# A change to a kernel

A Trainium2 kernel in Tile. Each change is traced through the code before it is run; then its result is given, and at the end why.

## The inputs

From the reference program:

~~~python
D_MODEL = 1024
BATCH = 1
SEQ = 512
DEPTH = 2
CHUNK = 64
N_META = 16
N_A_LAYERS = DEPTH // 2
N_B_LAYERS = DEPTH - N_A_LAYERS
D_RNN = 3 * D_MODEL // 2
N_LRU_BLOCKS = 16
LRU_BLOCK = D_RNN // N_LRU_BLOCKS
LRU_C = 8.0
CONV_A_WIDTH = 4
N_FOX_HEADS = 16
FOX_HEAD_DIM = D_MODEL // N_FOX_HEADS
Q_BLOCK = 128
D_FF = ((8 * D_MODEL // 3 + 255) // 256) * 256
CONV_F_WIDTH = 3
DN_ALPHA = (2 * DEPTH) ** 0.25
DN_BETA = (8 * DEPTH) ** -0.25
LN_EPS = 1e-5
kernel_name = "yoco_rglru_fox_convffn_deepnorm"
_drawn_inputs = setup_inputs
def setup_inputs(seed: int = 0) -> dict:
    key = jax.random.key(seed)
    ks = jax.random.split(key, 24)
    f32 = jnp.float32
    d = D_MODEL
    def nrm(k, shape, scale):
        return jax.random.normal(k, shape, f32) * scale
    u = jax.random.uniform(ks[9], (N_A_LAYERS, D_RNN), f32, 0.9, 0.999)
    a0 = u ** (1.0 / LRU_C)
    lam = jnp.log(a0) - jnp.log1p(-a0)
    kv_w = jnp.concatenate([
        nrm(ks[11], (d, d), d ** -0.5),
        nrm(ks[12], (d, d), d ** -0.5 * DN_BETA),
        nrm(ks[13], (d, N_FOX_HEADS), d ** -0.5),
    ], axis=1)
    return {
        "x": nrm(ks[0], (BATCH, SEQ, d), 1.0),
        "meta": nrm(ks[1], (N_META, d), 1.0),
        "a_w_in": nrm(ks[2], (N_A_LAYERS, d, 2 * D_RNN), d ** -0.5),
        "a_conv_w": nrm(ks[3], (N_A_LAYERS, CONV_A_WIDTH, D_RNN), CONV_A_WIDTH ** -0.5),
        "a_conv_b": nrm(ks[4], (N_A_LAYERS, D_RNN), 0.02),
        "a_w_r": nrm(ks[5], (N_A_LAYERS, N_LRU_BLOCKS, LRU_BLOCK, LRU_BLOCK), LRU_BLOCK ** -0.5),
        "a_b_r": nrm(ks[6], (N_A_LAYERS, D_RNN), 0.02),
        "a_w_i": nrm(ks[7], (N_A_LAYERS, N_LRU_BLOCKS, LRU_BLOCK, LRU_BLOCK), LRU_BLOCK ** -0.5),
        "a_b_i": nrm(ks[8], (N_A_LAYERS, D_RNN), 0.02),
        "a_lambda": lam,
        "a_w_out": nrm(ks[10], (N_A_LAYERS, D_RNN, d), D_RNN ** -0.5 * DN_BETA),
        "kv_w": kv_w,
        "kv_f_b": jax.random.uniform(ks[14], (N_FOX_HEADS,), f32, 1.0, 4.0),
        "b_w_in": nrm(ks[15], (N_B_LAYERS, d, 2 * d), d ** -0.5),
        "b_w_out": nrm(ks[16], (N_B_LAYERS, d, d), d ** -0.5 * DN_BETA),
        "f_w_in": nrm(ks[17], (DEPTH, d, 2 * D_FF), d ** -0.5),
        "f_conv_w": nrm(ks[18], (DEPTH, CONV_F_WIDTH, 2 * D_FF), CONV_F_WIDTH ** -0.5),
        "f_conv_b": nrm(ks[19], (DEPTH, 2 * D_FF), 0.02),
        "f_w_out": nrm(ks[20], (DEPTH, D_FF, d), D_FF ** -0.5 * DN_BETA),
        "ln1_g": 1.0 + nrm(ks[21], (DEPTH, d), 0.02),
        "ln1_b": nrm(ks[22], (DEPTH, d), 0.02),
        "ln2_g": 1.0 + nrm(ks[23], (DEPTH, d), 0.02),
        "ln2_b": nrm(jax.random.fold_in(key, 99), (DEPTH, d), 0.02),
    }
def setup_inputs(seed=0):
    import zlib
    import numpy as np
    out = dict(_drawn_inputs(seed))
    spreads = {}
    factors = {'a_b_r': 64.0,
     'a_b_i': 58.895,
     'kv_f_b': 166.704,
     'f_conv_b': 6.282,
     'kv_w': 3.006,
     'b_w_in': 4.486,
     'b_w_out': 3.584}
    for name, (base, spread) in spreads.items():
        noise = np.random.default_rng([zlib.crc32(name.encode()), seed]).standard_normal(out[name].shape)
        drawn = base * np.exp(spread * noise) if base else spread * noise
        out[name] = __import__('jax').numpy.asarray(drawn.astype(out[name].dtype))
    for name, factor in factors.items():
        out[name] = (out[name] * factor).astype(out[name].dtype)
    return out
~~~

## The kernel

This version passes the check below. Parts that the changes do not touch are left out, as marked.

~~~python
import math
from contextlib import ExitStack
import concourse.bass as bass
import concourse.tile as tile
from concourse import mybir
from concourse._compat import with_exitstack
F32 = mybir.dt.float32
F32R = mybir.dt.float32r
AF = mybir.ActivationFunctionType
ALU = mybir.AluOpType
AX = mybir.AxisListType
D, SEQ, META = 1024, 512, 16
T = SEQ + META
RNN, FF, HEADS, HD = 1536, 2816, 16, 64
KD, KR, KF = D // 128, RNN // 128, FF // 128
ALPHA = 4.0 ** 0.25
EPS = 1e-5
PAD = 4
SLOT = PAD + T
NG, NL = 45, 3
AHEAD, EARLY, URGENT = 50, 200, 200
BEFORE = "g0 g0 g1 g1"
SUMMED = "p1 p1"
STARTED = "p1 p1 v1"
PLAN = [
    "v1 v1 v1", "v1 p2 p2 p2", "p2 g2 g2", "p3 p3 p3 p3", "g3 g3 g4", "p4 p4 p4 p4", "v2 v2 v2 v2", "v2 g4 p5 p5",
    "p5 p5 g5 g5", "p6 p6 p6 p6", "v3 v3 v3 v3", "v3 p7 p7 p7", "p7 g6 g6 g7", "g7 e e e", "e e e e", "e e e"]
LRU_W = 960
LRU_AT = {"00": 0, "11": 128, "22": 256, "2": 384, "1": 416, "mid": 544, "12": 672, "10": 704, "mid lo": 832}
P_ACW, P_ACB, P_BR, P_BI, P_LAM = 0, 48, 60, 72, 84
P_FC = 96
P_LN = P_FC + 2 * 4 * 44
NPRM = P_LN + 2 * 4 * 8
class Slot:
    def __init__(self, ap):
        self.f, self.r = ap.bitcast(F32), ap.bitcast(F32R)
class Memory:
    def __init__(self, pool, n, name):
        self.pool, self.idle, self.count, self.name = pool, list(range(n)), 0, name
    def take(self, dtype):
        p = Place()
        p.owner, p.i = self, self.idle.pop(0)
        self.count += 1
        p.ap = self.pool.tile([128, 2 * SLOT], dtype, tag=f"{self.name}{p.i}", bufs=1, name=f"{self.name}_{self.count}")
        p.slots = [Slot(p.ap[:, :SLOT]), Slot(p.ap[:, SLOT:])]
        return p
class Place:
    def __getitem__(self, j):
        return self.slots[j]
    def free(self):
        self.owner.idle.append(self.i)
@with_exitstack
def trunk(ctx: ExitStack, tc: tile.TileContext, d, out):
    nc = tc.nc
    const = ctx.enter_context(tc.tile_pool(name="const", bufs=1))
    psum = ctx.enter_context(tc.tile_pool(name="psum", bufs=1, space=bass.MemoryType.PSUM))
    mem, loads = Memory(const, NG, "g"), Memory(const, NL, "l")
    turn, reserved = [0], set()
    def fresh_bank(i):
        return psum.tile([128, 512], F32, tag=f"b{i}", bufs=1, name="bank")
    def bank():
        while turn[0] % 8 in reserved:
            turn[0] += 1
        turn[0] += 1
        return fresh_bank((turn[0] - 1) % 8)
    prm = const.tile([128, NPRM], F32, name="prm")
    cst = const.tile([128, 272], F32, name="cst")
    small = const.tile([128, 176], F32, name="small")
    ones = const.tile([128, 128], F32, name="ones")
    fb = const.tile([128, HEADS], F32, name="fb")
    ident, tri = cst[:, 0:128], cst[:, 128:256]
    eps = small[:, 36:37]
    def col(i):
        return prm[:, i:i + 1]
    line, late = [None], [None]
    def kept(x, engine):
        if line[0]:
            tc.stamp_issue_order_token(x.ins, line[0] + engine)
        return x
    def tt(eng, o, a, b, op):
        return kept(eng.tensor_tensor(o, a, b, op=op), "v" if eng is nc.vector else "p")
    def stt(o, a, s, b, op0, op1):
        return kept(nc.vector.scalar_tensor_tensor(o, in0=a, scalar=s, in1=b, op0=op0, op1=op1), "v")
    def act(o, i, f, order=None, **k):
        x = nc.scalar.activation(o, i, f, **k)
        if order:
            tc.stamp_issue_order_token(x.ins, order)
            return x
        return kept(x, "a")
    def in_line(f):
        def run(*a, **k):
            line[0] = "norm"
            x = f(*a, **k)
            line[0] = None
            return x
        return run
    class Weights:
        def __init__(self, ap, per=8, width=128):
            self.ap, self.per, self.width = ap, per, width
            self.live = {}
        def get(self, i):
            n = i // self.per
            if n not in self.live:
                w = self.per * self.width
                raw, hi, lo = loads.take(F32), mem.take(F32R), mem.take(F32R)
                with tc.high_priority(EARLY):
                    nc.sync.dma_start(raw.ap[:, :w], self.ap[n])
                with tc.high_priority(AHEAD):
                    line[0] = late[0]
                    kept(nc.scalar.copy(hi.ap[:, :w], raw.ap[:, :w]), "a")
                    tt(nc.vector, lo.ap[:, :w], raw.ap[:, :w], hi.ap[:, :w].bitcast(F32), ALU.subtract)
                    line[0] = None
                raw.free()
                self.live[n] = hi, lo
            hi, lo = self.live[n]
            s = slice((i % self.per) * self.width, (i % self.per + 1) * self.width)
            return hi.ap[:, s], lo.ap[:, s]
        def ahead(self, n):
            for i in range(n):
                self.get(i * self.per)
        def drop(self, upto):
            for n in sorted(self.live):
                if (n + 1) * self.per <= upto:
                    for p in self.live.pop(n):
                        p.free()
    def mm(ps, w, x, first, last):
        nc.tensor.matmul(ps, lhsT=w, rhs=x, start=first, stop=last)
    def turned(ps, x):
        nc.tensor.transpose(ps, x, ident[:x.shape[0], :x.shape[0]])
    def project(ps, W, base, xs, cols, n=None, k0=0, between={}):
        n = n or len(xs)
        for k, x in enumerate(xs, k0):
            if k in between:
                between[k]()
            wh, wl = W.get(base + k)
            xh, xl = x[0].r[:, cols], x[1].r[:, cols]
            mm(ps, wh, xh, k == 0, False)
            mm(ps, wh, xl, False, False)
            mm(ps, wl, xh, False, k == n - 1)
    def project_all(units, xs, between={}):
        n = len(xs)
        for k, x in enumerate(xs):
            if k in between:
                between[k]()
            for ps, W, base, cols in units:
                project(ps, W, base, [x], cols, n, k)
    def split(p, src, cols, rows=slice(0, 128), func=AF.Copy, **k):
        act(p[0].r[rows, cols], src, AF.Copy)
        tt(nc.vector, p[1].r[rows, cols], src, p[0].f[rows, cols], ALU.subtract)
    def split_half(p, src, cols):
        act(p[0].r[:, cols], src, AF.Copy, scale=0.5)
        stt(p[1].r[:, cols], src, 0.5, p[0].f[:, cols], ALU.mult, ALU.subtract)
    def tok(a, n):
        return slice(PAD + a, PAD + a + n)
    A = slice(PAD, SLOT)
# ... lines 156 to 159 left out
    for _ in range(11):
        nc.tensor.matmul(warm[:, 0:128], lhsT=ones, rhs=ones, start=True, stop=True)
    xs, x32 = [], [mem.take(F32) for _ in range(KD // 2)]
    W_rec0, W_rec = Weights(d["w_rec0"], per=3), Weights(d["w_rec"])
    for k in range(KD):
        p = mem.take(F32R)
        for s in (p[0], p[1]):
            nc.gpsimd.memset(s.f[:, :PAD], 0.0)
        xs.append(p)
    for k in range(KD):
        w = x32[k // 2][k % 2].f[:, A]
        with tc.high_priority(EARLY):
            nc.sync.dma_start(w, d["x"][k])
        W_rec0.get(3 * k)
        with tc.high_priority(AHEAD):
            split(xs[k], w, A)
        if k == 3:
            nc.sync.dma_start(prm, d["prm"])
    def log1p_series(o, e, t1, t2):
        nc.vector.tensor_scalar(t1, e, 2.0, None, op0=ALU.add)
        nc.vector.reciprocal(t2, t1)
        tt(nc.vector, t1, e, t2, ALU.mult)
        tt(nc.vector, t2, t1, t1, ALU.mult)
        nc.vector.tensor_scalar(o, t2, 1.0 / 15.0, None, op0=ALU.mult)
        for n in (13, 11, 9, 7, 5, 3):
            stt(o, o, 1.0 / n, t2, ALU.add, ALU.mult)
        stt(o, o, 1.0, t1, ALU.add, ALU.mult)
        nc.vector.tensor_scalar(o, o, 2.0, None, op0=ALU.mult)
    m8, p4 = small[:, 0:12], small[:, 12:24]
    def decay_rates():
        lam = prm[:, P_LAM:P_LAM + KR]
        w0, w1, w2, w3 = (small[:, 40 + 12 * i:52 + 12 * i] for i in range(4))
        act(w0, lam, AF.Abs)
        act(w0, w0, AF.Exp, scale=-1.0)
        log1p_series(w3, w0, w1, w2)
        nc.vector.tensor_scalar(w1, lam, -1.0, 0.0, op0=ALU.mult, op1=ALU.max)
        tt(nc.vector, w1, w1, w3, ALU.add)
        nc.vector.tensor_scalar(m8, w1, -8.0, None, op0=ALU.mult)
        nc.vector.tensor_scalar(p4, w1, 4.0, None, op0=ALU.mult)
        nc.sync.dma_start(cst, d["cst"])
        nc.sync.dma_start(fb, d["fb"])
    class Norm:
        def __init__(self, old, old32, halves, layer, which, tail, keep=True, last=False):
            self.old, self.old32, self.halves, self.tail, self.keep, self.last = old, old32, halves, tail, keep, last
            self.base = P_LN + (layer * 4 + which * 2) * 8
            self.rp, self.banks = None, {}
        def r(self, m, c):
            return self.rp[m // 2][m % 2].f[:, c]
        def add(self, m, h, ps, first, final):
            t0, n = self.halves[h]
            c = tok(t0, n)
            if self.rp is None:
                self.rp = self.old32 or [mem.take(F32) for _ in range(KD // 2)]
            r = self.r(m, c)
            early = KD - self.tail
            if final and m >= early:
                in_line(self.late)(m, h, c, ps[:, :n])
                return
            if first and self.old32:
                stt(r, self.old32[m // 2][m % 2].f[:, c], ALPHA, ps[:, :n], ALU.mult, ALU.add)
            elif first:
                hi, lo = self.old[m].slots
                stt(r, lo.f[:, c], ALPHA, ps[:, :n], ALU.mult, ALU.add)
                stt(r, hi.f[:, c], ALPHA, r, ALU.mult, ALU.add)
            else:
                tt(nc.vector, r, r, ps[:, :n], ALU.add)
            if not final:
                return
            if m == 0 and h == 0:
                self.S, self.Q, self.X = mem.take(F32), mem.take(F32), mem.take(F32)
            S, s = self.S[0].f[:, c], self.S[1].f[:, c]
            if m == 1:
                tt(nc.gpsimd, S, self.r(0, c), r, ALU.add)
            elif 1 < m < early:
                tt(nc.vector if m == early - 1 else nc.gpsimd, S, S, r, ALU.add)
        def late(self, m, h, c, ps):
            r, S = self.r(m, c), self.S[0].f[:, c]
            tt(nc.vector, r, r, ps, ALU.add)
            tt(nc.vector, S, S, r, ALU.add)
            self.square(m, h, c)
        @in_line
        def center(self, h, first):
            t0, n = self.halves[h]
            c = tok(t0, n)
            early = KD - self.tail
            S, s = self.S[0].f[:, c], self.S[1].f[:, c]
            mean = bank()[:, :n]
            mm(mean, ones, S, True, True)
            act(s, mean, AF.Copy, scale=KD / early)
            stt(S, s, -float(early), S, ALU.mult, ALU.add)
            for k in range(early):
                tt(nc.vector, self.r(k, c), self.r(k, c), s, ALU.subtract)
                self.square(k, h, c)
            for k in range(early, KD):
                r = self.r(k, c)
                if not first:
                    tt(nc.vector, r, r, s, ALU.subtract)
                elif self.old32:
                    stt(r, self.old32[k // 2][k % 2].f[:, c], ALPHA, s, ALU.mult, ALU.subtract)
                else:
                    hi, lo = self.old[k].slots
                    stt(r, lo.f[:, c], ALPHA, s, ALU.mult, ALU.subtract)
                    stt(r, hi.f[:, c], ALPHA, r, ALU.mult, ALU.add)
            act(small[:, 38:39], self.X[1].f[:, c.start:c.start + 1], AF.Sqrt)
        def square(self, m, h, c):
            r, q = self.r(m, c), self.Q[0].f[:, c]
            e = nc.vector if m >= KD - self.tail else nc.gpsimd
            if m == 0:
                act(q, r, AF.Square)
            else:
                x = (self.X[0], self.X[1], self.Q[1])[m % 3].f[:, c]
                act(x, r, AF.Square)
                tt(e, q, q, x, ALU.add)
        def places(self, h):
            n = self.halves[h][1]
            blocks = -(-n // 128)
            w = -(-n // blocks // 32) * 32
            return w, [min(i * w, n - w) for i in range(blocks)]
        def its_bank(self, i, h):
            if h == 0:
                b = bank()
                self.banks[i] = (turn[0] - 1) % 8
                return b
            return fresh_bank(self.banks[i])
        @in_line
        def measure(self, h):
            t0 = self.halves[h][0]
            w, at = self.places(h)
            B = len(at)
            self.shift = self.its_bank(0, h)
            ps = self.shift[:, 496:]
            for q, src in enumerate((self.S[0], self.Q[0])):
                for i, o in enumerate(at):
                    mm(ps[:w, 4 * q + i:4 * q + i + 1], src.f[:, PAD + t0 + o:PAD + t0 + o + w], ones[:, 0:1], True, True)
            few = small[:, 144 + 16 * h:160 + 16 * h]
            sh, v = few[:w, 0:B], few[:w, 4:4 + B]
            kept(nc.vector.tensor_copy(sh, ps[:w, 0:B]), "v")
            tt(nc.vector, v, sh, sh, ALU.mult)
            tt(nc.vector, v, ps[:w, 4:4 + B], v, ALU.subtract)
            act(v, v, AF.Sqrt, bias=eps[:w])
            self.v = v
        open = None
        def spread(self, h, new):
            chunk = in_line(self.chunk)
            yield in_line(self.begin)(h)
            for m in range(KD):
                yield chunk(h, m, new)
            yield in_line(self.lows)()
        def begin(self, h):
            t0, n = self.halves[h]
            c = tok(t0, n)
            w, at = self.places(h)
            kept(nc.vector.reciprocal(self.v, self.v), "v")
            few = small[:, 144 + 16 * h:160 + 16 * h]
            self.rstd = self.its_bank(1, h)
            for o, x in ((self.shift, few[:w, 0:4]), (self.rstd, few[:w, 4:8])):
                for i, a in enumerate(at):
                    mm(o[:, a:a + w], x[:, i:i + 1].broadcast_to([w, 128]), ident[:w, :w], True, True)
            s = self.S[1].f[:, c]
            act(s, self.shift[:, :n], AF.Copy)
            act(self.Q[0].f[:, c], self.rstd[:, :n], AF.Copy)
            for m in range(KD):
                r = self.r(m, c)
                if m < 3:
                    tt(nc.vector, r, r, self.shift[:, :n], ALU.subtract)
                else:
                    tt(nc.gpsimd, r, r, s, ALU.subtract)
        def chunk(self, h, m, new):
            t0, n = self.halves[h]
            c = tok(t0, n)
            r = self.r(m, c)
            g, b = col(self.base + m), col(self.base + 8 + m)
            stt(r, r, g, self.rstd[:, :n] if m < 2 else self.Q[0].f[:, c], ALU.mult, ALU.mult)
            if self.last:
                act(r, r, AF.Identity, bias=b)
                nc.sync.dma_start(out[m][:, t0 - META:t0 - META + n], r)
                return
            p = new[m]
            act(p[0].r[:, c], r, AF.Identity, bias=b)
            self.lows()
            self.open = p[1].r[:, c], r, b, p[0].f[:, c], ALU.add, ALU.subtract
        def lows(self):
            if self.open:
                stt(*self.open)
            self.open = None
        def residual(self):
            for h, (t0, n) in enumerate(self.halves):
                for m in range(KD):
                    r = self.r(m, tok(t0, n))
                    nc.gpsimd.tensor_scalar(r, r, 1.0, col(self.base + 8 + m), op0=ALU.mult, op1=ALU.add)
        def fresh(self):
            new = []
            for m in range(KD):
                p = mem.take(F32R)
                for s in p.slots:
                    nc.gpsimd.memset(s.f[:, :PAD], 0.0)
                new.append(p)
            return new
        def close(self):
            keep = self.keep
            if keep:
                self.residual()
            for p in ([] if keep else self.rp) + [self.S, self.Q, self.X]:
                p.free()
            return self.rp if keep else None
    def out_unit(W, base, ins, norm, m, h, first, final, held={}, between={}, get=bank):
        K = len(ins)
        t0, n = norm.halves[h]
        if (m, h) in held:
            ps, k, b = held[m, h]
            reserved.remove(b)
        else:
            ps, k = get(), 0
        project(ps[:, :n], W, base + m * K, ins[k:], tok(t0, n), K, k, between)
        norm.add(m, h, ps, first, final)
        if h == 1:
            W.drop(base + (m + 1) * K)
    def out_hold(W, base, ins, K, norm, m, h):
        t0, w = norm.halves[h]
        ps = bank()
        reserved.add((turn[0] - 1) % 8)
        project(ps[:, :w], W, base + m * K, ins, tok(t0, w), K)
        return ps, len(ins), (turn[0] - 1) % 8
    def out_last(W, base, ins, norm, first, following, held={}, tail=None):
        cut = KD - norm.tail
        for m in range(cut):
            for h in range(2):
                out_unit(W, base, ins, norm, m, h, first and not tail, True, held)
        for V, n in following:
            V.ahead(n)
        norm.center(0, first)
        W, base, ins = tail or (W, base, ins)
        K = len(ins)
        for m in range(cut, KD):
            with tc.high_priority(URGENT):
                out_unit(W, base, ins, norm, m, 0, first, True, held)
            if m == cut:
                norm.center(1, first)
        norm.new = new = None if norm.last else norm.fresh()
        norm.steps = [norm.spread(i, new) for i in range(2)]
        def step(n):
            for _ in range(n):
                next(norm.steps[0])
        hooks = {cut: {K-1: lambda: norm.measure(0)}, cut + 1: {3: lambda: step(1), K - 1: lambda: step(2)}}
        for m in range(cut, KD):
            with tc.high_priority(URGENT):
                out_unit(W, base, ins, norm, m, 1, first, True, {}, hooks.get(m, {}))
                if m > cut and m < KD - 1:
                    step(1)
        for p in ins + (norm.old if first and not norm.old32 else []):
            p.free()
        if norm.last:
            with tc.high_priority(URGENT):
                for _ in norm.steps[0]:
                    pass
                norm.measure(1)
                for _ in norm.steps[1]:
                    pass
        return new
    def rest(norm):
        first, second = norm.steps
        def before(k):
            late[0] = 'norm'
            with tc.high_priority(URGENT):
                for _ in range(3 if k == 0 else 1):
                    next(first, None)
                if k == 1:
                    norm.measure(1)
                if k >= 5:
                    for _ in range(3 if k < KD - 1 else KD + 1):
                        next(second, None)
        return {k: lambda k=k: before(k) for k in range(KD)}
    HALVES = [(0, 272), (272, 256)]
    NEED = [(14, 258), (272, 256)]
    used = {}
    def gbank(first, n):
        used[first] = used.get(first, -1) + 1
        return fresh_bank(first + used[first] % n)
    W_lru, W_gate = Weights(d["w_lru"], per=1, width=LRU_W), Weights(d["w_gate"])
    xc, ax, stacks = [], [], {}
    def stack(g):
        x0, x1, x2 = xc[3 * g:3 * g + 3]
        p, e = mem.take(F32R), mem.take(F32R)
        first, second, ends = p[0], p[1], e[0]
        f0, f1, f2 = (ax[3 * g + i][1].f for i in range(3))
        stacks[g] = p, e
        def high(o, to, x, of):
            nc.gpsimd.tensor_scalar(o.r[to, A], x[of, A], 1.0, 0.0, op0=ALU.mult, op1=ALU.add)
        def low(o, to, p, x, of):
            tt(nc.vector, o.r[to, A], x[of, A], p[0].f[of, A], ALU.subtract)
        r = [slice(32 * i, 32 * i + 32) for i in range(4)]
        top, bottom = slice(0, 64), slice(64, 128)
        high(ends, r[3], f0, r[3])
        low(ends, r[2], x0, f0, r[3])
        high(first, top, f1, top)
        low(first, bottom, x1, f1, top)
        high(second, bottom, f1, bottom)
        low(second, top, x1, f1, bottom)
        high(ends, r[0], f2, r[0])
        low(ends, r[1], x2, f2, r[0])
    def recurrent_in(g):
        first = {}
        if g == 0:
            for k in range(KD):
                for m in range(3):
                    for t0, n in HALVES:
                        if k == 0:
                            first[m, t0] = fresh_bank(len(first))
                        project(first[m, t0][:, :n + 4], W_rec0, 3 * k + m - k, xs[k:k + 1], slice(t0, t0 + n + 4), KD, k)
            W_rec0.drop(3 * KD)
        for m in range(3 * g, 3 * g + 3):
# ... lines 471 to 529 left out
    def gate_project(m):
        q = ax[m]
        for t0, n in HALVES:
            ps = gbank(0, 4)
            c = tok(t0, n)
            project(ps[:, :n], W_gate, m * KD, xs, c)
            if m < KR - 3:
                nc.vector.tensor_copy(q[0].f[:, c], ps[:, :n])
            else:
                act(q[0].f[:, c], ps[:, :n], AF.Gelu_apprx_tanh, order="lru")
        W_gate.drop((m + 1) * KD)
    def gate_finish(m):
        q, p = ax[m], mem.take(F32R)
        if m < KR - 3:
            act(q[0].f[:, A], q[0].f[:, A], AF.Gelu_apprx_tanh, order="lru")
        tt(nc.vector, q[1].f[:, A], q[0].f[:, A], q[1].f[:, A], ALU.mult)
        split(p, q[1].f[:, A], A)
        q.free()
        ps_in.append(p)
# ... lines 549 to 569 left out
    W_fin = [Weights(d[f"w_fin{i}"]) for i in range(2)]
    W_aout, norm = Weights(d["w_aout"]), Norm(None, x32, HALVES, 0, 0, 2)
    held = {(0, i): out_hold(W_aout, 0, ps_in[:-1], KR, norm, 0, i) for i in range(2)}
    h = out_last(W_aout, 0, ps_in, norm, True, [(W_fin[0], 4)], held)
    def conv_ffn(layer, before, halves, norm, following):
        h, h32 = before.new, before.rp
        norm.old32 = h32
        W, V = W_fin[layer], Weights(d[f"w_fout{layer}"])
        base = P_FC + layer * 4 * 44
        cols = slice(PAD + halves[0][0], PAD + halves[1][0] + halves[1][1])
        gs, ts = [], {}
        def conv(m, v, half, ps):
            t0, n = halves[half]
            i = base + 22 * v + m
            x = ts[m][v].f[:, tok(t0, n)]
            act(x, ps[:, 2:n + 2], AF.Identity, scale=col(i + 88), bias=col(i + 132))
            stt(x, ps[:, 1:n + 1], col(i + 44), x, ALU.mult, ALU.add)
            stt(x, ps[:, 0:n], col(i), x, ALU.mult, ALU.add)
            if half == 1:
                W.drop((2 * m + v + 1) * KD)
        def part(m, v, half):
            t0, n = halves[half]
            ps = bank()
            return ps[:, :n + 2], W, (2 * m + v) * KD, slice(PAD + t0 - 2, PAD + t0 + n)
        def first_chunks():
            mv = [(m, v) for m in range(2) for v in range(2)]
            for half in range(2):
                units = [part(m, v, half) for m, v in mv]
                project_all(units, h, {} if half else rest(before))
                if half == 0:
                    for m in range(2):
                        ts[m] = mem.take(F32)
                for (m, v), u in zip(mv, units):
                    conv(m, v, half, u[0])
            before.close()
        def gated(m):
            t = ts[m]
            a, b = t[0].f[:, cols], t[1].f[:, cols]
            act(a, a, AF.Gelu_apprx_tanh)
            tt(nc.vector, b, a, b, ALU.mult)
            p = mem.take(F32R)
            split(p, b, cols)
            t.free()
            gs.append(p)
        first_chunks()
        gated(0)
        gated(1)
        half_way = KF // 2
        for m in range(2, KF):
            if m == 3:
                late[0] = None
            ts[m] = mem.take(F32)
            for v in range(2):
                for half in range(2):
                    u = part(m, v, half)
                    project(u[0], W, u[2], h, u[3])
                    conv(m, v, half, u[0])
            if m == half_way:
                for k in range(KD):
                    for half in range(2):
                        out_unit(V, 0, gs, norm, k, half, True, False)
                for p in gs:
                    p.free()
                gs = []
            gated(m)
        for p in h:
            p.free()
        held = {(0, i): out_hold(V, KD * half_way, gs[:-1], half_way, norm, 0, i) for i in range(2)}
        return out_last(V, KD * half_way, gs, norm, False, following, held)
    W_v0, W_g = Weights(d["w_v0"], per=2, width=256 + HEADS), Weights(d["w_g"])
    W_k, W_q = Weights(d["w_k"]), Weights(d["w_q"])
    after = Norm(None, None, HALVES, 0, 1, 2, keep=False)
    h = conv_ffn(0, norm, HALVES, after, [(W_v0, 4), (W_k, 1), (W_q, 1)])
    R = slice(0, HEADS)
    zf, lf, cs = mem.take(F32), mem.take(F32R), mem.take(F32R)
    z, e, t1, t2, lg = (zf[0].f[:, 80 * i:80 * i + 80] for i in range(5))
    xm, upto = cs[1].r[:, :48 * KD], lf.ap[:, 160:160 + SEQ]
    raw = loads.take(F32)
    nc.sync.dma_start(raw.ap[:, :SEQ], d["upto"])
    nc.gpsimd.tensor_scalar(upto, raw.ap[:, :SEQ], 1.0, 0.0, op0=ALU.mult, op1=ALU.add)
    raw.free()
    nc.gpsimd.memset(z[:, :HEADS], 0.0)
    def forget():
        act(e, z, AF.Abs)
        act(e, e, AF.Exp, scale=-1.0)
        log1p_series(lg, e, t1, t2)
        stt(z, z, 0.0, lg, ALU.min, ALU.subtract)
        hi, lo = lf.ap[:, 0:80], lf.ap[:, 80:160]
        act(hi, z, AF.Copy)
        tt(nc.vector, lo, z, hi.bitcast(F32), ALU.subtract)
    def forget_sums():
        for t0, n in HALVES:
            c = tok(t0, n)
            ps = gbank(6, 2)[:HEADS, :n]
            blocks = [(b, a, w) for b, (a, w) in enumerate(VT) if a < t0 + n]
            for b, a, w in blocks:
                x = max(a, t0)
                u = min(x - a, SEQ - (t0 + n - x))
                for j in range(2):
                    i = 80 * j + HEADS * b
                    mm(ps[:, x - t0:], lf.ap[:w, i:i + HEADS], upto[:w, u:u + t0 + n - x], b == j == 0, j == 1 and b == blocks[-1][0])
            C = [cs[0].r[32 * i:32 * i + HEADS, c] for i in range(4)]
            act(C[0], ps, AF.Copy)
            tt(nc.vector, C[1], ps, cs[0].f[R, c], ALU.subtract)
            act(C[2], ps, AF.Copy, scale=-1.0)
            tt(nc.vector, C[3], cs[0].f[R, c], ps, ALU.subtract)
        lf.free()
        zf.free()
    sg, sg0 = [], const.tile([128, 8, 2], F32, name="sg0")
    def gate_unit(m, half, ps=None):
        t0, n = NEED[half]
        if m % 2 == 0 and half == 0:
            sg.append(mem.take(F32))
        c = tok(t0, n)
        if ps is None:
            ps = gbank(0, 2)
# ... lines 686 to 693 left out
    VT = [(0, 16)] + [(16 + 128 * i, 128) for i in range(4)]
    V = {}
    def value_weights(quarter, k):
        return W_v.get((quarter - 1) * KD + k) if quarter else W_v0.get(k)
# ... lines 698 to 712 left out
    def value_place(quarter, ti, ps):
        w = 256 if quarter else 256 + HEADS
        return ps[:VT[ti][1] if ti else 48, :w]
# ... lines 716 to 744 left out
    def value_unit(quarter, ti):
        ps = value_place(quarter, ti, gbank(0, 2))
        for k in range(KD):
            value_part(quarter, ti, ps, k)
        value_done(quarter, ti, ps)
    nc.gpsimd.memset(xm.bitcast(F32), 0.0)
    QB, KB = [[mem.take(F32R) for _ in range(2)] for _ in range(2)]
    PM, MP = mem.take(F32R), mem.take(F32R)
# ... lines 753 to 763 left out
    def pair_unit(j, which, half, ps=None):
# ... lines 765 to 768 left out
        t0, n = (NEED if which else HALVES)[half]
        W = W_q if which else W_k
# ... lines 771 to 774 left out
        a, lo = pairs[j][which], pairs[j][2][which]
        hi = a[1]
# ... lines 777 to 793 left out
    def pair_start(j):
        bias_rows(j)
        pair_unit(j, 0, 0)
    def bias_rows(j):
        for hp in range(2):
            r, o = 2 * j + hp, 64 - 64 * hp
            nc.sync.dma_start(QB[j % 2][hp].f[o + 2:o + 4, :T], cs[0].f[r:r + 33:32, A])
            nc.sync.dma_start(KB[j % 2][hp].f[o:o + 2, :T], cs[0].f[64 + r:97 + r:32, A])
    m0 = const.tile([2, HEADS, META], F32, name="m0")
    st0 = const.tile([2, 3, HEADS], F32, name="st0")
    heads = {}
    def scores(i):
        j, hp = i // 2, i % 2
        ka, qa, kb, qb = pairs[j][0], pairs[j][1], KB[j % 2], QB[j % 2]
        XY = mem.take(F32)
        Z = heads[i - 1][2] if hp else mem.take(F32)
        X, Y, Z0 = XY[0], XY[1], Z[hp]
        P = [None, X.f[:, 0:144], X.f[:, 144:416], Y.f[:, 0:400], Z0.f[:, 0:528]]
# ... lines 812 to 815 left out
        for ti, (t0, n) in ((4, VT[4]), (3, VT[3]), (2, VT[2]), (1, VT[1]), (0, (14, 2))):
# ... lines 817 to 851 left out
    def weigh_early(i):
        P = heads[i][0]
        E1, E2 = mem.take(F32R), mem.take(F32R)
        E3 = heads[i - 1][5] if i % 2 else mem.take(F32R)
        heads[i] += (E1, E2, E3)
        b1 = gbank(5, 3)
        for ti in range(1, 5):
            turned(b1[:, (ti - 1) * 128:ti * 128], P[ti][:, 16:144])
        split(E1, b1, slice(0, 512))
        b2 = gbank(5, 3)
        for ti in range(2, 5):
            turned(b2[:, (ti - 2) * 128:(ti - 1) * 128], P[ti][:, 144:272])
        turned(b2[:, 384:512], P[4][:, 400:528])
        split(E2, b2, slice(0, 512))
    def weigh_meta(i):
        P, pm = heads[i][0], PM[i % 2]
        bm = gbank(5, 3)
        for ti in range(1, 5):
            turned(bm[0:16, (ti - 1) * 128:ti * 128], P[ti][:, 0:16])
        act(pm.r[0:16, 0:512], bm[0:16, :], AF.Copy)
        act(pm.r[64:80, 0:512], bm[0:16, :], AF.Copy)
        tt(nc.vector, pm.r[32:48, 0:512], bm[0:16, :], pm.f[0:16, 0:512], ALU.subtract)
    def weigh_late(i):
        P, E3 = heads[i][0], heads[i][5][i % 2]
        b3 = gbank(5, 3)
        for ti in range(3, 5):
            turned(b3[:, (ti - 3) * 128:(ti - 2) * 128], P[ti][:, 272:400])
        act(E3.r[:, 0:256], b3[:, :256], AF.Copy)
        tt(nc.vector, E3.r[:, 256:512], b3[:, :256], E3.f[:, 0:256], ALU.subtract)
        heads[i][1].free()
        if i % 2:
            heads[i][2].free()
    og = []
    def mix(i):
        j, hp = i // 2, i % 2
        P, XY, Z, E1, E2, E3 = heads[i]
        e3 = E3[hp].r
        ch = j // 4
        vc = slice((j % 4) * 128, (j % 4) * 128 + 128)
        o = gbank(5, 3)
        for ti, ph, pl in ((1, E1[0].r[:, 0:512], E1[1].r[:, 0:512]), (2, E2[0].r[:, 0:384], E2[1].r[:, 0:384]),
                           (4, E2[0].r[:, 384:512], E2[1].r[:, 384:512]), (3, e3[:, 0:256], e3[:, 256:512])):
            vh, vl = (s.r[:, vc] for s in V[ti, ch].slots)
            ot = o[:, (ti - 1) * 128:]
            mm(ot[:, :ph.shape[1]], vh, ph, ti == 1, False)
            mm(ot[:, :ph.shape[1]], vh, pl, False, False)
            mm(ot[:, :ph.shape[1]], vl, ph, False, False)
        mm(o, V[0, ch][0].r[0:80, vc], PM[hp].r[0:80, 0:512], False, True)
        s_out = sg[j // 2][j % 2].f
        x = s_out[own[hp], PAD + META:]
        stt(x, x, 1.0, o[own[hp], :], ALU.add, ALU.mult)
        E1.free()
        E2.free()
        if hp:
            E3.free()
            p = mem.take(F32R)
            split_half(p, s_out[:, PAD + META:], slice(PAD + META, SLOT))
            og.append(p)
            if j % 2:
                sg[j // 2].free()
            if j % 4 == 3:
                for ti in range(1, 5):
                    V[ti, ch].free()
    def meta_softmax(heads):
        n = len(heads)
        hb = [2, n, META]
        x = m0[:, heads[0]:heads[0] + n, :]
        a, b, c = (st0[:, i, heads[0]:heads[0] + n] for i in range(3))
        tt(nc.vector, x, x, cst[0:2, 256:272].unsqueeze(1).broadcast_to(hb), ALU.add)
        nc.vector.tensor_reduce(a, x, axis=AX.X, op=ALU.max)
        tt(nc.vector, x, x, a.unsqueeze(2).broadcast_to(hb), ALU.subtract)
        act(x, x, AF.Exp)
        nc.vector.tensor_reduce(b, x, axis=AX.X, op=ALU.add)
        nc.vector.reciprocal(c, b)
        tt(nc.vector, x, x, c.unsqueeze(2).broadcast_to(hb), ALU.mult)
    def meta_weigh(heads):
        ps = gbank(5, 3)
        for i in heads:
            turned(ps[0:16, 2 * i:2 * i + 2], m0[:, i, :])
        pm, c = MP[0], slice(2 * heads[0], 2 * heads[-1] + 2)
        act(pm.r[0:16, c], ps[0:16, c], AF.Copy)
        act(pm.r[64:80, c], ps[0:16, c], AF.Copy)
        tt(nc.vector, pm.r[32:48, c], ps[0:16, c], pm.f[0:16, c], ALU.subtract)
    def meta_mix(heads):
        ps = gbank(5, 3)
        for i in heads:
            j = i // 2
            mm(ps[:, 2 * i:2 * i + 2], V[0, j // 4][0].r[0:80, (j % 4) * 128:(j % 4) * 128 + 128], MP[0].r[0:80, 2 * i:2 * i + 2], True, True)
        js = slice(heads[0] // 2, heads[-1] // 2 + 1)
        for hp in range(2):
            o = ps[own[hp], 0:32].rearrange("p (j x q) -> p j x q", x=2, q=2)[:, js, hp, :]
            x = sg0[own[hp], js]
            stt(x, x, 1.0, o, ALU.add, ALU.mult)
    def meta_rows(j):
        split_half(og[j], sg0[:, j, :], tok(14, 2))
    W_bout, norm, held = [Weights(d[f"w_bout{i}"], per) for i, per in enumerate((6, 5, 8))], Norm(h, None, NEED, 1, 0, 3), {}
    def early_unit(m, half):
        out_unit(W_bout[0], 0, og[:6], norm, m, half, True, False, get=lambda: gbank(0, 2))
    def hold(m):
        held[m, 0] = out_hold(W_bout[2], -5 * KD, og[:6], KD, norm, m, 0)
    def unit(f, *a):
        return lambda: f(*a)
    tasks = {f"v{q}": [unit(value_unit, q, ti) for ti in range(5)] for q in range(1, 4)}
    for j in range(KD):
        tasks[f"p{j}"] = [unit(pair_start, j)] + [unit(pair_unit, j, w, x) for w, x in ((0, 1), (1, 0), (1, 1))]
        tasks[f"g{j}"] = [unit(gate_unit, j, x) for x in range(2)]
    tasks["e"] = [unit(early_unit, m, half) for m in range(5) for half in range(2)]
    def run(names):
        for name in names:
            tasks[name].pop(0)()
    for half in range(2):
        tiles = ((1, 2), (3, 4))[half]
        vs = [value_place(0, ti, bank()) for ti in tiles]
        k_ps, q_ps = bank(), bank()
        (kt, kn), (qt, qn) = HALVES[half], NEED[half]
        between = {} if half else rest(after)
        for k in range(KD):
            if k in between:
                between[k]()
            for ti, ps in zip(tiles, vs):
                value_part(0, ti, ps, k)
            project(k_ps[:, :kn], W_k, 0, [h[k]], tok(kt, kn), KD, k)
            project(q_ps[:, :qn], W_q, 0, [h[k]], tok(qt, qn), KD, k)
        for ti, ps in zip(tiles, vs):
            value_done(0, ti, ps)
        pair_unit(0, 0, half, k_ps)
        pair_unit(0, 1, half, q_ps)
        if half == 0:
            W_g.ahead(1)
    after.close()
    W_g.ahead(2)
    for k in range(KD):
        for i in range(2):
            nc.gpsimd.tensor_scalar(xm[:, 48 * k + 32 * i:48 * k + 32 * i + META], h[k][i].f[:, tok(0, META)], 1.0, 0.0, op0=ALU.mult, op1=ALU.add)
    value_unit(0, 0)
    W_k.get(KD)
    forget()
    run(BEFORE.split())
# ... lines 990 to 992 left out
    step = scores(0)
    late[0] = None
    for name in STARTED.split():
        next(step, None)
        run([name])
    for _ in step:
        pass
    batches = range(0, 12), range(12, 16)
    for i in range(HEADS):
        now = PLAN[i].split()
        step = scores(i + 1) if i < HEADS - 1 else iter(range(3))
        now = [[]] * (4 - len(now)) + [[x] for x in now]
        batch = batches[i == HEADS - 1] if i in (11, HEADS - 1) else None
        if i == 12:
            for j in range(6):
                meta_rows(j)
        weigh_early(i)
        run(now[0])
        next(step)
        weigh_meta(i)
        if batch:
            meta_weigh(batch)
        run(now[1])
        next(step)
        weigh_late(i)
        if batch:
            meta_mix(batch)
        run(now[2])
        next(step)
        if i in (10, HEADS - 2):
            meta_softmax(batches[i > 10])
        run(now[3])
        if i == HEADS - 1:
            turn[0] = 2
            hold(5)
        mix(i)
    hold(6)
    meta_rows(6)
    meta_rows(7)
    for p in [cs, PM, MP, V[0, 0], V[0, 1]] + QB + KB:
        p.free()
    out_last(W_bout[1], 0, og[6:], norm, True, [(W_fin[1], 4)], held, (W_bout[2], -5 * KD, og))
    LAST = [(16, 256), (272, 256)]
    conv_ffn(1, norm, LAST, Norm(None, None, LAST, 1, 1, 2, keep=False, last=True), [])
def _tiles(w, order=None):
    k, m = w.shape
    return w.reshape(k // 128, 128, m // 128, 128).transpose(2, 0, 1, 3)
def _pack(t, per=8):
    n, p, c = t.shape
    return t.reshape(n // per, per, p, c).transpose(0, 2, 1, 3).reshape(n // per, p, per * c)
def _cols(v):
    return v.reshape(-1, 128).T
def _layout(i):
    import numpy as np
    a = {}
    x = np.concatenate([i["meta"], i["x"][0]], axis=0).T
    a["x"] = x.reshape(KD, 128, T)
    win = i["a_w_in"][0]
    a["w_gate"] = _pack(_tiles(win[:, :RNN]).reshape(-1, 128, 128))
# ... lines 1052 to 1055 left out
    for g in range(4):
        for t, name in enumerate(("a_w_r", "a_w_i")):
            full = np.zeros((384, 384), np.float32)
            for b in range(4):
                full[96 * b:96 * b + 96, 96 * b:96 * b + 96] = i[name][0, 4 * g + b]
            t = lru[g, t]
            for c in range(3):
                t[:, 128 * c:128 * c + 128] = full[128 * c:128 * c + 128, 128 * c:128 * c + 128]
            last, begin = full[128:192, 96:128], full[192:256, 256:288]
            t[0:64, 384:416] = t[64:128, 384:416] = t[64:128, 672:704] = begin
            t[0:64, 512:544] = t[64:128, 512:544] = t[0:64, 800:832] = last
            t[0:32, 544:672] = t[32:64, 544:672] = t[0:32, 832:960] = full[256:288, 128:256]
            t[64:96, 544:672] = t[96:128, 544:672] = t[96:128, 832:960] = full[96:128, 128:256]
# ... lines 1069 to 1101 left out
def kernel(**inputs):
# ... lines 1103 to 1107 left out
    aps = {k: nc.dram_tensor(k + "_d", v.shape, mybir.dt.from_np(v.dtype), kind="ExternalInput").ap() for k, v in arrays.items()}
    out = nc.dram_tensor("out_d", (KD, 128, SEQ), F32, kind="ExternalOutput").ap()
# ... lines 1110 to 1116 left out
~~~

## The check

Each version is built for the chip and then run in the instruction-level simulator with its race detector on. The run must end, and the outputs must be finite and agree with the reference within bounds. A version can fail by a data race, a semaphore race, a deadlock, NaN or inf, wrong values, a read of memory that it has not written, or a refusal by the build. The simulator fills memory that was never written with NaN and refuses most reads of bytes that still belong to an earlier tile. Tile gives a tile its slot at its first write; tiles of one tag take their slots in the order in which the code first writes them, while other ready work may be reordered; a deadlock over slots is found when the kernel is built.

## Change 1, to the kernel above

~~~diff
--- before.py
+++ after.py
@@ -205,11 +205,13 @@
             self.rp, self.banks = None, {}
         def r(self, m, c):
             return self.rp[m // 2][m % 2].f[:, c]
+        def take(self):
+            self.rp = self.old32 or [mem.take(F32) for _ in range(KD // 2)]
         def add(self, m, h, ps, first, final):
             t0, n = self.halves[h]
             c = tok(t0, n)
             if self.rp is None:
-                self.rp = self.old32 or [mem.take(F32) for _ in range(KD // 2)]
+                self.take()
             r = self.r(m, c)
             early = KD - self.tail
             if final and m >= early:
@@ -232,6 +234,14 @@
                 tt(nc.gpsimd, S, self.r(0, c), r, ALU.add)
             elif 1 < m < early:
                 tt(nc.vector if m == early - 1 else nc.gpsimd, S, S, r, ALU.add)
+        def begin_late(self, ms):
+            for m in ms:
+                for t0, n in self.halves:
+                    c = tok(t0, n)
+                    r = self.r(m, c)
+                    hi, lo = self.old[m].slots
+                    act(r, lo.f[:, c], AF.Copy, scale=ALPHA)
+                    stt(r, hi.f[:, c], ALPHA, r, ALU.mult, ALU.add)
         def late(self, m, h, c, ps):
             r, S = self.r(m, c), self.S[0].f[:, c]
             tt(nc.vector, r, r, ps, ALU.add)
@@ -253,7 +263,7 @@
             for k in range(early, KD):
                 r = self.r(k, c)
                 if not first:
-                    tt(nc.vector, r, r, s, ALU.subtract)
+                    tt(nc.vector if k < early + 2 else nc.gpsimd, r, r, s, ALU.subtract)
                 elif self.old32:
                     stt(r, self.old32[k // 2][k % 2].f[:, c], ALPHA, s, ALU.mult, ALU.subtract)
                 else:
@@ -263,7 +273,7 @@
             act(small[:, 38:39], self.X[1].f[:, c.start:c.start + 1], AF.Sqrt)
         def square(self, m, h, c):
             r, q = self.r(m, c), self.Q[0].f[:, c]
-            e = nc.vector if m >= KD - self.tail else nc.gpsimd
+            e = nc.vector if m >= max(KD - self.tail, KD - 2) else nc.gpsimd
             if m == 0:
                 act(q, r, AF.Square)
             else:
@@ -362,7 +372,7 @@
             for p in ([] if keep else self.rp) + [self.S, self.Q, self.X]:
                 p.free()
             return self.rp if keep else None
-    def out_unit(W, base, ins, norm, m, h, first, final, held={}, between={}, get=bank):
+    def out_products(W, base, ins, norm, m, h, held={}, between={}, get=bank):
         K = len(ins)
         t0, n = norm.halves[h]
         if (m, h) in held:
@@ -371,31 +381,32 @@
         else:
             ps, k = get(), 0
         project(ps[:, :n], W, base + m * K, ins[k:], tok(t0, n), K, k, between)
-        norm.add(m, h, ps, first, final)
         if h == 1:
             W.drop(base + (m + 1) * K)
+        return ps
+    def out_unit(W, base, ins, norm, m, h, first, final, held={}, between={}, get=bank):
+        norm.add(m, h, out_products(W, base, ins, norm, m, h, held, between, get), first, final)
     def out_hold(W, base, ins, K, norm, m, h):
         t0, w = norm.halves[h]
         ps = bank()
         reserved.add((turn[0] - 1) % 8)
         project(ps[:, :w], W, base + m * K, ins, tok(t0, w), K)
         return ps, len(ins), (turn[0] - 1) % 8
-    def out_last(W, base, ins, norm, first, following, held={}, tail=None):
+    def out_last(W, base, ins, norm, first, following, held={}):
         cut = KD - norm.tail
         for m in range(cut):
             for h in range(2):
-                out_unit(W, base, ins, norm, m, h, first and not tail, True, held)
+                out_unit(W, base, ins, norm, m, h, first, True, held)
         for V, n in following:
             V.ahead(n)
         norm.center(0, first)
-        W, base, ins = tail or (W, base, ins)
         K = len(ins)
         for m in range(cut, KD):
             with tc.high_priority(URGENT):
                 out_unit(W, base, ins, norm, m, 0, first, True, held)
             if m == cut:
                 norm.center(1, first)
-        norm.new = new = None if norm.last else norm.fresh()
+        norm.new = new = norm.fresh()
         norm.steps = [norm.spread(i, new) for i in range(2)]
         def step(n):
             for _ in range(n):
@@ -408,14 +419,45 @@
                     step(1)
         for p in ins + (norm.old if first and not norm.old32 else []):
             p.free()
+        return new
+    def out_halves(parts, norm, following, held, pace):
+        early = KD - norm.tail
+        for h in range(2):
+            waiting = []
+            for m in range(KD):
+                with tc.high_priority(URGENT):
+                    W, base, ins = parts[m]
+                    ps = out_products(W, base, ins, norm, m, h, held)
+                    if m < early:
+                        norm.add(m, h, ps, False, True)
+                    else:
+                        waiting.append((m, ps))
+                    if m == early + 1:
+                        norm.center(h, False)
+                    if m > early:
+                        for x in waiting:
+                            norm.add(x[0], h, x[1], False, True)
+                        waiting = []
+                    if h and m in pace:
+                        pace[m]()
+                if m == early and h == 0:
+                    for V, n in following:
+                        V.ahead(n)
+                if m == KD - 1 and h == 0:
+                    norm.new = None if norm.last else norm.fresh()
+                    norm.steps = [norm.spread(i, norm.new) for i in range(2)]
         if norm.last:
             with tc.high_priority(URGENT):
-                for _ in norm.steps[0]:
-                    pass
                 norm.measure(1)
-                for _ in norm.steps[1]:
-                    pass
-        return new
+                for x in norm.steps:
+                    for _ in x:
+                        pass
+        return norm.new
+    def paced(norm, at, steps):
+        def some(n):
+            for _ in range(n):
+                next(norm.steps[0], None)
+        return {at: lambda: norm.measure(0), **{m: (lambda n=n: some(n)) for m, n in steps.items()}}
     def rest(norm):
         first, second = norm.steps
         def before(k):
@@ -634,6 +676,9 @@
             gated(m)
         for p in h:
             p.free()
+        if norm.last:
+            held = {(i, 0): out_hold(V, KD * half_way, gs[:-1], half_way, norm, i, 0) for i in range(2)}
+            return out_halves([(V, KD * half_way, gs)] * KD, norm, following, held, paced(norm, 0, {1: 1, 2: 2, 3: 2, 4: 2, 5: 2, 6: 2}))
         held = {(0, i): out_hold(V, KD * half_way, gs[:-1], half_way, norm, 0, i) for i in range(2)}
         return out_last(V, KD * half_way, gs, norm, False, following, held)
     W_v0, W_g = Weights(d["w_v0"], per=2, width=256 + HEADS), Weights(d["w_g"])
@@ -944,7 +989,7 @@
             stt(x, x, 1.0, o, ALU.add, ALU.mult)
     def meta_rows(j):
         split_half(og[j], sg0[:, j, :], tok(14, 2))
-    W_bout, norm, held = [Weights(d[f"w_bout{i}"], per) for i, per in enumerate((6, 5, 8))], Norm(h, None, NEED, 1, 0, 3), {}
+    W_bout, norm, held = [Weights(d[f"w_bout{i}"], per) for i, per in enumerate((6, 5, 8))], Norm(h, None, NEED, 1, 0, 4), {}
     def early_unit(m, half):
         out_unit(W_bout[0], 0, og[:6], norm, m, half, True, False, get=lambda: gbank(0, 2))
     def hold(m):
@@ -1006,6 +1051,8 @@
         if i == 12:
             for j in range(6):
                 meta_rows(j)
+            norm.take()
+            norm.begin_late(range(5, KD))
         weigh_early(i)
         run(now[0])
         next(step)
@@ -1031,9 +1078,14 @@
     meta_rows(7)
     for p in [cs, PM, MP, V[0, 0], V[0, 1]] + QB + KB:
         p.free()
-    out_last(W_bout[1], 0, og[6:], norm, True, [(W_fin[1], 4)], held, (W_bout[2], -5 * KD, og))
+    for p in h:
+        p.free()
+    parts = [(W_bout[1], 0, og[6:])] * 5 + [(W_bout[2], -5 * KD, og)] * 3
+    out_halves(parts, norm, [(W_fin[1], 4)], held, paced(norm, 2, {4: 1, 5: 2, 6: 3}))
+    for p in og:
+        p.free()
     LAST = [(16, 256), (272, 256)]
-    conv_ffn(1, norm, LAST, Norm(None, None, LAST, 1, 1, 2, keep=False, last=True), [])
+    conv_ffn(1, norm, LAST, Norm(None, None, LAST, 1, 1, 5, keep=False, last=True), [])
 def _tiles(w, order=None):
     k, m = w.shape
     return w.reshape(k // 128, 128, m // 128, 128).transpose(2, 0, 1, 3)
~~~

### Trace

1. Hunks in order.
- `Norm.take` factors out the claim of four `mem` places for `rp`.
- `begin_late(ms)` writes ALPHA·old into `r(m, c)`.
- `center` moves some subtractions to GpSimd (SBUF only).
- `square` picks its add engine by `max(KD - tail, KD - 2)`.
- `out_unit` is split into `out_products` plus `norm.add`.
- `out_last` loses `tail` and its `last` branch.
- `out_halves` runs all eight m of half 0, then half 1, with deferred adds; `paced` holds hooks.
- `conv_ffn` uses `out_halves` for the last norm, with held (0,0) and (1,0).
- The layer 1 norm's tail goes 3 to 4. `norm.take()` and `begin_late(range(5, KD))` run at i == 12.
- At the end `h` is freed before `out_halves`, and `og` after; the last tail is 5.

2. Arithmetic of the attention norm. m 0..4 start in the "e" tasks with `first=True, final=False`, giving ALPHA·old + ps. m 5..7 start from `begin_late` as ALPHA·(lo + hi). In `out_halves`, `first` is always False: m 0..3 add directly and 4 waits. At m = 5, `center(h, False)` subtracts s from r(4..7), then m 4 and 5 enter `late`. m 6 and 7 follow at once. r(4) lacks only its second part when centred, as `late` then adds `ps`. S becomes S − 4s and gains centred r. The sums agree.

3. Do first reads have writers? S, Q, X are taken at m == 0, h == 0 with `final`. S is first written at m == 1. Q is written by `square(0)` in `center`, before the adds. X[1] is written by `square(1)` before the Sqrt that reads its first column. For early = 3 in the last norm, m = 1 and 2 write and extend S (m == early − 1 on Vector), and `center` comes at m = 4, with 3 and 4 waiting. This also holds.

4. GpSimd operands: `center` uses r and s, both SBUF. In `square`, r, q and x are SBUF. `late` reads PSUM on Vector. No GpSimd access touches PSUM, which the Trainium skill's PSUM page forbids.

5. Banks. For norm 1, (5,0) and (6,0) are held, and `reserved.remove` runs when each is fetched. In half 0, m = 4 waits in one bank, m = 5 uses its held one, and `center` takes another. Eight banks suffice. `measure(0)` at m = 2 of half 1 fixes banks[0]; `begin` runs at m = 4, two product banks later, so no wrap occurs before the shift is read.

6. Hooks: norm 1 gives 1+2+3 = 6 of 10 steps, and `rest` advances the others. The last norm gives 11 with `next(..., None)`, then runs both generators to their end. `measure(0)` precedes `begin(0)`.

7. Places in the last norm. W_fout tiles 88..175 are 11 groups, each hi and lo: 22 places. `gs` is 11, `rp` 4, S/Q/X 3, in total 40 of `NG` = 45. For norm 1 at the end of half 0: `og` 8, rp 4, S/Q/X 3, W_bout[1] two groups 4, W_bout[2] three groups 6, W_fin[1] four groups 8, `fresh` 8, total 41. Both fit, helped by freeing `h`.

8. What does the early `norm.take()` do at i == 12? `Memory.take` is `self.idle.pop(0)` on a Python list of 45, with no waiting: an empty list raises while the kernel is built. The live set at the start of i = 12 must be counted.
- `h`: 8 (from `fresh`, freed only at the end).
- `cs` 1, `QB` and `KB` 4, `PM` and `MP` 2.
- `V[0,0]`, `V[0,1]`, `V[1..4, 1]`: 6, since `V[ti, 0]` went at j = 3.
- `og` 0..5: 6. `sg[2]` was freed at j = 5.
Subtotal 27.

9. Pairs: `pairs[j]` has `[0]`, `[1]` and `[2]`, the last indexed by `which` as two slots, so three places appear to be used. Pair 7 was started in PLAN[11] ("v3 p7 p7 p7"). Pair 6 is still needed by `scores(13)`, which runs during i = 12. That adds 6: 33. The allocation and free lines are left out, so this part rests on the uses printed.
`scores(12)` left XY and Z: 35. W_q's group for pair 7 is live, hi and lo, because its half 1 is the fourth p7: 37.

10. Run i = 12 with PLAN[12] = "p7 g6 g6 g7".
- `norm.take()`: +4, 41.
- `weigh_early(12)`, i even: E1, E2, E3, 44.
- `run(now[0])`, p7: W_q's group dropped after half 1 (presumably), 42.
- `next(step)`: `scores(13)` takes XY, with Z shared: 43.
- `run(now[1])`, g6 half 0: `sg.append(mem.take(F32))` gives 44. Then W_g group 6 needs hi and lo: 46.
`hi` takes place 45 and `lo` finds `idle` empty. Nothing frees between: XY of head 12 goes in `weigh_late`, which is later, and E1 to E3 not before `mix(12)`.

11. Is the count consistent with the passing code? Without the early take the same point is 42. At i = 13 the old code at its first "e", in `now[1]`: 27 + pair 7 (3) + sg[3] (1) + XY and Z of 13 (2) + E1, E2, E3 (3) + XY and Z of 14 (2) + rp (4) + a W_bout[0] group (2) = 44. At i = 7 with p5 it is 43. All lie within 45, so the model fits a budget that is nearly full, and four places one iteration earlier exceed it by one.

12. Could pair 6 be gone before g6? Only one `next` of `scores(13)` has run, out of three, and ti = 4 comes first; ti = 3..0 still need K and Q. A release of K, Q and their lows by the first yield would leave 43 and avoid the failure. The lines are left out, but such an early release is implausible.

13. Weighing: order, values, banks and operand legality all close. The riskiest spot is `norm.take()` at i == 12, against `self.idle.pop(0)`. The count gives 46 places for 45, which would stop the build with no space before any run. The forecast is a build refusal, with doubt from the hidden pair and score lines. If the hidden lines save a place, the version should pass.

Verdict before the run: the build refuses it (chance of passing: 42 in 100).

### Result

The version deadlocked.

~~~text
DeadlockException: Deadlock detected!
Tile l_168_12438 (needed by I-12441, InstDMACopy from kernel.py::107) is waiting for a slot of tag 'l2' of pool 'const' (bufs=1); all of that tag's slots are held by l_165_12246.
Tile l_169_12506 (needed by I-12509, InstDMACopy from kernel.py::107) is waiting for a slot of tag 'l0' of pool 'const' (bufs=1); all of that tag's slots are held by l_166_12308.
Tile bank_11959 (needed by I-11960, InstMatmult from kernel.py::127) is waiting for a slot of tag 'b6' of pool 'psum' (bufs=1); all of that tag's slots are held by bank_11933.
Tile l_176_12958 (needed by I-12961, InstDMACopy from kernel.py::107) is waiting for a slot of tag 'l1' of pool 'const' (bufs=1); all of that tag's slots are held by l_173_12766.
Tile g_628_12767 (needed by I-12770, InstTensorCopy from kernel.py::110) is waiting for a slot of tag 'g32' of pool 'const' (bufs=1); all of that tag's slots are held by g_588_11630.
If the tiles on a line above must be live at the same time, raise bufs= for their tag or give some of them another tag.
  line 1162, in kernel: with tile.TileContext(nc) as tc:
~~~

## Trying a fix

The "b6" line is the root: bank_11959 is written by "mm" while bank_11933 holds the slot. After "hold(6)" "turn" is 4. Half 0 uses 4, 5, 6, 7, 0, "center" 1, m 7 uses 2. Half 1: 3, 4, 5, "measure(0)" 6, then 7, 0, "rstd" 1, then 2, "center" 3, then 4, 5. The chunks of "first_chunks" therefore get 6, 7, 0, 1. In "rest", "measure(1)" reuses "self.banks[0]", bank 6, at k = 1, urgently, while the first chunk still needs its products k = 1..7; likely those stall behind it. Bank 1 repeats the clash in "begin(1)". The earlier "measure" at m 2 set this off; the load and weight lines likely follow. A repair can keep both banks from "bank()" until half 1 reclaims them; "its_bank" covers every norm.

~~~diff
--- before.py
+++ after.py
@@ -290,5 +290,7 @@
                 b = bank()
                 self.banks[i] = (turn[0] - 1) % 8
+                reserved.add(self.banks[i])
                 return b
+            reserved.remove(self.banks[i])
             return fresh_bank(self.banks[i])
         @in_line
~~~

With 6 and 1 reserved, the four open chunks take 7, 0, 2, 3, all of whose earlier users are finished in code order. "measure(1)" and "begin(1)" then release the two banks, and the next four chunks take 4, 5, 6, 7. The last norm skips the same way, and at most two banks are withheld there. The "out_last" norms keep their rotation. A second fault in order or values, hidden by the deadlock, remains the main doubt. Chance of passing: 77 in 100.

The patched version passed the check.

The run confirms that withholding both banks clears the deadlock and that the check finds no second fault behind it; it was made in the simulator, and the patched version was not run on a chip. The patch cures the fault and undoes no line of the change. It withholds one bank of the rotation from `measure(0)` on and a second from `begin(0)` on, each until half 1 takes it back, so other tiles share the remaining six. The run does not show how the scheduler stalled.

## Why change 1 failed

The code gives each bank tag `bufs=1`, and a bank's tile is released only after its last accumulation and read. Where PE keeps the order of the code, as `manual_schedule` makes it do here, code that fetches a bank again by a stored number must therefore not stand between the first and last products of a unit open in that bank. Before the change the rotation gave `measure` bank 4 and `begin` bank 6, and the units opened in 0 to 3.

On a chip. The build stops while the instructions are being ordered, so no program exists and nothing reaches a chip.

The trace in hindsight. Step 5 stopped at "no wrap occurs before the shift is read", which covers h = 0 only. `its_bank` reuses both banks for h = 1, and step 6 passed "`rest` advances the others" without asking which banks were open. Continuing step 5's rotation past `begin` into `first_chunks` would have shown the overlap. Step 13's claim that the banks close is false for the same reason. So is its sentence that the version should pass if the hidden lines save a place: the list of places did not run out, and the two banks still clashed.

Steps 8 to 12 forecast an exhausted `idle` list at i = 12. That is false: the build passed that point and stopped over slots while ordering, and the patched version passed with the early `norm.take()` in place. The 46 rested on assumed lifetimes for pair 6 and a W_q group, whose deciding lines are left out, and step 11's agreement with the passing code only showed totals under 45, not that the model was right. The refusal in the verdict came true for another reason.

To carry over. When a change alters how many banks a rotating counter hands out, or at which point of the rotation a bank's number is stored, continue the rotation into the next phase and compare every bank fetched again by a stored number with the accumulations open at that moment, including those in hooks between k steps.
